# Zero matmuls added on TensorE before the normalised-activation transposes, the FFN accumulators and the output projection

A Trainium2 kernel in raw Bass, reviewed for correctness before it was run.

## The reference

~~~python
import jax
import jax.numpy as jnp
from jax import lax
import numpy as np
D_MODEL = 1024
BATCH = 1
SEQ = 256
DEPTH = 2
HEAD_DIM = 64
H_A = 4
H_B = 4
H_C = 8
D_MIX = (H_A + H_B + H_C) * HEAD_DIM
IDX_HEADS = 8
IDX_DIM = 64
TOPK_MAX = 256
DILATIONS = ((128, 1), (512, 4), (2048, 16))
Q_BLOCK = 128
D_FF = 2816
N_MOD = 9
IN_COLS = 3 * D_MIX + IDX_HEADS * IDX_DIM + IDX_DIM + IDX_HEADS
EPS = 1e-6
kernel_name = 'hybrid_dsa_stickbreak_dilated_macaron_adaln'
def rms_norm(x, gain):
    xf = x.astype(jnp.float32)
    y = xf * lax.rsqrt(jnp.mean(xf * xf, axis=-1, keepdims=True) + EPS)
    return (y * gain.astype(jnp.float32)).astype(x.dtype)
def modulate(h, shift, scale):
    return h * (1 + scale) + shift
def swiglu(h, w_gate, w_up, w_down):
    g = jnp.einsum('bsd,df->bsf', h, w_gate)
    u = jnp.einsum('bsd,df->bsf', h, w_up)
    return jnp.einsum('bsf,fd->bsd', jax.nn.silu(g) * u, w_down)
def alibi_slopes():
    n = H_A + H_C
    slopes = jnp.exp2(-8.0 * jnp.arange(1, n + 1, dtype=jnp.float32) / n)
    idx = np.arange(n)
    return slopes[idx[idx % 3 == 2]], slopes[idx[idx % 3 != 2]]
def to_blocks(a):
    b, s = a.shape[0], a.shape[1]
    return jnp.moveaxis(a.reshape(b, s // Q_BLOCK, Q_BLOCK, *a.shape[2:]), 1, 0)
def from_blocks(a):
    nb, b = a.shape[0], a.shape[1]
    return jnp.moveaxis(a, 0, 1).reshape(b, nb * Q_BLOCK, *a.shape[3:])
def dsa_attention(q, k, v, qi, ki, wi, slopes, topk):
    s_len = q.shape[1]
    kpos = jnp.arange(s_len)
    scale = HEAD_DIM ** -0.5
    idx_scale = (IDX_DIM ** -0.5) * (IDX_HEADS ** -0.5)
    def block(args):
        qb, qib, wib, t0 = args
        tpos = t0 + jnp.arange(Q_BLOCK)
        rel = jnp.einsum('bthe,bse->bhts', qib, ki).astype(jnp.float32)
        score = jnp.einsum('bth,bhts->bts', wib.astype(jnp.float32), jax.nn.relu(rel)) * idx_scale
        score = jnp.where(kpos[None, None, :] <= tpos[None, :, None], score, -jnp.inf)
        _, sel = lax.top_k(score, topk)
        kg = jax.vmap(lambda kk, ii: kk[ii])(k, sel)
        vg = jax.vmap(lambda vv, ii: vv[ii])(v, sel)
        dist = tpos[None, :, None] - sel
        logits = jnp.einsum('bthd,btkhd->bhtk', qb, kg).astype(jnp.float32) * scale
        logits = logits - slopes[None, :, None, None] * dist[:, None].astype(jnp.float32)
        logits = jnp.where((dist >= 0)[:, None], logits, -jnp.inf)
        p = jax.nn.softmax(logits, axis=-1).astype(v.dtype)
        return jnp.einsum('bhtk,btkhd->bthd', p, vg)
    nb = s_len // Q_BLOCK
    out = lax.map(block, (to_blocks(q), to_blocks(qi), to_blocks(wi), jnp.arange(nb) * Q_BLOCK))
    return from_blocks(out)
def stick_breaking_attention(q, k, v):
    s_len = q.shape[1]
    kpos = jnp.arange(s_len)
    scale = HEAD_DIM ** -0.5
    def block(args):
        qb, t0 = args
        tpos = t0 + jnp.arange(Q_BLOCK)
        z = jnp.einsum('bthd,bshd->bhts', qb, k).astype(jnp.float32) * scale
        strict = kpos[None, :] < tpos[:, None]
        log_1m = jnp.where(strict, jax.nn.log_sigmoid(-z), 0.0)
        log_stay = lax.cumsum(log_1m, axis=3, reverse=True) - log_1m
        a = jnp.where(strict, jnp.exp(jax.nn.log_sigmoid(z) + log_stay), 0.0)
        return jnp.einsum('bhts,bshd->bthd', a.astype(v.dtype), v)
    nb = s_len // Q_BLOCK
    out = lax.map(block, (to_blocks(q), jnp.arange(nb) * Q_BLOCK))
    return from_blocks(out)
def dilated_attention(q, k, v, slopes):
    s_len = q.shape[1]
    scale = HEAD_DIM ** -0.5
    def block(args):
        qb, t0 = args
        tpos = t0 + jnp.arange(Q_BLOCK)
        lses, outs = [], []
        for window, dil in DILATIONS:
            dist = jnp.arange(window // dil + 1) * dil
            kidx = tpos[:, None] - dist[None, :]
            valid = kidx >= 0
            kidx = jnp.maximum(kidx, 0)
            kg = k[:, kidx]
            vg = v[:, kidx]
            logits = jnp.einsum('bthd,btnhd->bhtn', qb, kg).astype(jnp.float32) * scale
            logits = logits - slopes[:, None, None] * dist.astype(jnp.float32)[None, None, :]
            logits = jnp.where(valid[None, None], logits, -jnp.inf)
            m = jnp.max(logits, axis=-1, keepdims=True)
            p = jnp.exp(logits - m)
            l = jnp.sum(p, axis=-1, keepdims=True)
            outs.append(jnp.einsum('bhtn,btnhd->bthd', (p / l).astype(v.dtype), vg))
            lses.append(m + jnp.log(l))
        w = jax.nn.softmax(jnp.stack(lses, axis=0), axis=0)
        w = jnp.transpose(w, (0, 1, 3, 2, 4)).astype(v.dtype)
        return sum(w[i] * outs[i] for i in range(len(DILATIONS)))
    nb = s_len // Q_BLOCK
    out = lax.map(block, (to_blocks(q), jnp.arange(nb) * Q_BLOCK))
    return from_blocks(out)
def token_mixing(h, w_in, qn_a, kn_a, qn_c, kn_c, g_out, w_out, slopes_a, slopes_c):
    b, s_len, _ = h.shape
    topk = min(TOPK_MAX, s_len // 4)
    proj = jnp.einsum('bsd,de->bse', h, w_in)
    sizes = [H_A * HEAD_DIM] * 3 + [IDX_HEADS * IDX_DIM, IDX_DIM, IDX_HEADS] + [H_B * HEAD_DIM] * 3 + [H_C * HEAD_DIM] * 3
    offsets = np.cumsum(sizes)[:-1].tolist()
    qa, ka, va, qi, ki, wi, qb, kb, vb, qc, kc, vc = jnp.split(proj, offsets, axis=-1)
    heads = lambda t, n: t.reshape(b, s_len, n, HEAD_DIM)
    o_a = dsa_attention(rms_norm(heads(qa, H_A), qn_a), rms_norm(heads(ka, H_A), kn_a), heads(va, H_A),
                        qi.reshape(b, s_len, IDX_HEADS, IDX_DIM), ki, wi, slopes_a, topk)
    o_b = stick_breaking_attention(heads(qb, H_B), heads(kb, H_B), heads(vb, H_B))
    o_c = dilated_attention(rms_norm(heads(qc, H_C), qn_c), rms_norm(heads(kc, H_C), kn_c), heads(vc, H_C), slopes_c)
    wa, wb = H_A * HEAD_DIM, H_B * HEAD_DIM
    g_a, g_b, g_c = jnp.split(g_out, [wa, wa + wb])
    y = jnp.concatenate([rms_norm(o_a.reshape(b, s_len, -1), g_a),
                         rms_norm(o_b.reshape(b, s_len, -1), g_b),
                         rms_norm(o_c.reshape(b, s_len, -1), g_c)], axis=-1)
    return jnp.einsum('bse,ed->bsd', y, w_out)
def setup_inputs(seed: int = 0) -> dict:
    key = jax.random.key(seed)
    ks = jax.random.split(key, 24)
    f32 = jnp.float32
    L, D = DEPTH, D_MODEL
    def nrm(k, shape, scale):
        return jax.random.normal(k, shape, f32) * scale
    def gain(k, shape):
        return 1.0 + 0.05 * jax.random.normal(k, shape, f32)
    return {
        'x': nrm(ks[0], (BATCH, SEQ, D), 1.0),
        'c': nrm(ks[1], (BATCH, D), 1.0),
        'w_ada': nrm(ks[2], (L, D, N_MOD * D), 0.5 * D ** -0.5),
        'b_ada': nrm(ks[3], (L, N_MOD * D), 0.02),
        'norm_ffn1': gain(ks[4], (L, D)),
        'w_gate1': nrm(ks[5], (L, D, D_FF), D ** -0.5),
        'w_up1': nrm(ks[6], (L, D, D_FF), D ** -0.5),
        'w_down1': nrm(ks[7], (L, D_FF, D), D_FF ** -0.5),
        'norm_mix': gain(ks[8], (L, D)),
        'w_in': nrm(ks[9], (L, D, IN_COLS), D ** -0.5),
        'qn_a': gain(ks[10], (L, HEAD_DIM)),
        'kn_a': gain(ks[11], (L, HEAD_DIM)),
        'qn_c': gain(ks[12], (L, HEAD_DIM)),
        'kn_c': gain(ks[13], (L, HEAD_DIM)),
        'g_out': gain(ks[14], (L, D_MIX)),
        'w_out': nrm(ks[15], (L, D_MIX, D), D_MIX ** -0.5),
        'norm_ffn2': gain(ks[16], (L, D)),
        'w_gate2': nrm(ks[17], (L, D, D_FF), D ** -0.5),
        'w_up2': nrm(ks[18], (L, D, D_FF), D ** -0.5),
        'w_down2': nrm(ks[19], (L, D_FF, D), D_FF ** -0.5),
    }
def reference(x, c, w_ada, b_ada, norm_ffn1, w_gate1, w_up1, w_down1, norm_mix, w_in, qn_a, kn_a, qn_c, kn_c,
              g_out, w_out, norm_ffn2, w_gate2, w_up2, w_down2):
    slopes_a, slopes_c = alibi_slopes()
    cond = jax.nn.silu(c)
    for l in range(DEPTH):
        mod = jnp.einsum('bd,de->be', cond, w_ada[l]) + b_ada[l]
        sh1, sc1, g1, sh2, sc2, g2, sh3, sc3, g3 = [m[:, None, :] for m in jnp.split(mod, N_MOD, axis=-1)]
        h = modulate(rms_norm(x, norm_ffn1[l]), sh1, sc1)
        x = x + 0.5 * g1 * swiglu(h, w_gate1[l], w_up1[l], w_down1[l])
        h = modulate(rms_norm(x, norm_mix[l]), sh2, sc2)
        x = x + g2 * token_mixing(h, w_in[l], qn_a[l], kn_a[l], qn_c[l], kn_c[l], g_out[l], w_out[l], slopes_a, slopes_c)
        h = modulate(rms_norm(x, norm_ffn2[l]), sh3, sc3)
        x = x + 0.5 * g3 * swiglu(h, w_gate2[l], w_up2[l], w_down2[l])
    return x
_drawn_inputs = setup_inputs
def setup_inputs(seed=0):
    import zlib
    import numpy as np
    out = dict(_drawn_inputs(seed))
    spreads = {}
    factors = {'norm_ffn1': 3.479,
     'qn_a': 6.543,
     'kn_a': 7.548,
     'qn_c': 5.5,
     'kn_c': 6.939,
     'norm_ffn2': 4.286}
    for name, (base, spread) in spreads.items():
        noise = np.random.default_rng([zlib.crc32(name.encode()), seed]).standard_normal(out[name].shape)
        drawn = base * np.exp(spread * noise) if base else spread * noise
        out[name] = jnp.asarray(drawn.astype(out[name].dtype))
    for name, factor in factors.items():
        out[name] = (out[name] * factor).astype(out[name].dtype)
    return out
~~~

## The kernel before

This version passed the check below.

Parts that the change does not touch are left out, as marked.

~~~python
from contextlib import ExitStack
import numpy as np
import concourse.bass as bass
from concourse import mybir
F32 = mybir.dt.float32
F32R = mybir.dt.float32r
BF16 = mybir.dt.bfloat16
I32 = mybir.dt.int32
ALU = mybir.AluOpType
ACT = mybir.ActivationFunctionType
AX_X = mybir.AxisListType.X
P = 128
HD = 64
H_A, H_B, H_C, H_I = 4, 4, 8, 8
DILATIONS = ((128, 1), (512, 4), (2048, 16))
EPS = 1e-6
NEG = -1e30
TAKEN = -3e38
CW = 256
NSLOT = 3
N_MOD = 9
GRP = 4
# ... lines 23 to 26 left out
def build(nc, x, c, w_ada, b_ada, norm_ffn1, w_gate1, w_up1, w_down1, norm_mix, w_in, qn_a, kn_a, qn_c, kn_c,
          g_out, w_out, norm_ffn2, w_gate2, w_up2, w_down2, out):
    _, S, D = x.shape
    L = w_in.shape[0]
    FF = w_gate1.shape[2]
    KT = D // P
    TT = S // P
    NF = FF // CW
    FT = FF // P
    HALF = 512
    TOPK = min(256, S // 4)
# ... lines 38 to 40 left out
    CHUNKS = [("qi", 0), ("qi", 1), ("ki", 0), ("kc", 0), ("qc", 0), ("vc", 0), ("kb", 0), ("qb", 0),
              ("kc", 1), ("qc", 1), ("ka", 0), ("qa", 0), ("vb", 0), ("vc", 1), ("va", 0)]
    NC = len(CHUNKS)
    NORMED = [n for n, (k, _) in enumerate(CHUNKS) if k in ("ka", "qa", "kc", "qc")]
    GAIN = {"qa": 0, "ka": 1, "qc": 2, "kc": 3}
    OUT_CHUNKS = [(0, 1), (1, 1), (2, 1), (3, 1), (4, 2), (6, 2)]
    U_FFN = (0, NF + NC // NSLOT + len(OUT_CHUNKS) // NSLOT)
    U_IN = NF
    U_OUT = NF + NC // NSLOT
    U_LAYER = U_FFN[1] + NF
    ADA_L = N_MOD * D // CW
    AHEAD = 2 * D // CW
    MID = ADA_L - 3 * NF
    CT = CW // P
    assert MID == 3 and KT * N_MOD == ADA_L * CT
    ADA_PRE = 2
    ADA_TURNS = (NF + 2 + NF, NF + 1)
# ... lines 58 to 64 left out
    with ctx:
        def sb(name, shape, dt=F32):
            return ctx.enter_context(nc.sbuf_tensor(name, shape, dt))
        def sem(name):
            return ctx.enter_context(nc.semaphore(name))
# ... lines 70 to 93 left out
        upper = sb("upper", [P, P])
        zero16 = sb("zero16", [P, P], BF16)
        LG = [sb(f"LG{k}", [P, 4 * S]) for k in range(2)]
        pT = sb("pT", [P, 3, GRP, P])
# ... lines 98 to 123 left out
        GATE_HELD = (0, 3 * D, 0)
        GATE_BIAS = (0, 1, 0)
        pre_ada = [ada[:, :, :, :]] + [raws[:, 0:2, :].rearrange("p a (k n) -> p a k n", k=KT), heads[:, :, :].rearrange("p (a k) n -> p a k n", a=2)] + [ada[:, :, :, :]]
        pre_acc = [acc[:, 0:2, :]] + [w.rearrange("p (a n) -> p a n", a=2) for w in (gate[:, 0:HALF], gate[:, HALF:D], eb[:, 0:HALF])]
        rows = vs[0:N_MOD + 4, :, :]
        score = acc
# ... lines 130 to 146 left out
        PS = [ctx.enter_context(nc.psum_tensor(f"bank{i}", [P, HALF], F32)) for i in range(8)]
        DB = PS[0:4]
        GB, UB0, UB1, SB_ = PS[4], PS[5], PS[6], PS[7]
        PROJ = [PS[0], PS[1], PS[7]]
        EVEN, ODD, SSB, TRB, PVB = PS[3], PS[4], PS[2], PS[5], PS[6]
        CUM = (PS[2], PS[0], PS[1])
# ... lines 153 to 211 left out
        PAIRS = ["rel0", "rel1", "rel2", "C00", "C01", "Z0", "Z1", "C10", "C11", "A0", "A1"]
        SOFT = ["C00", "C01", "C10", "C11", "A0", "A1"]
        TRS = [(s, b) for s in SOFT for b in range(int(s[-1]) + 1)]
        PVS = ["C00", "C01", "C10", "B0", "C11", "B1", "A0", "A1"]
        PAIR_READS = PAIRS[3:]
        TPB = ((PS[4], PS[5]), (PS[6], PS[7]))
        GATES = ((PS[4], PS[5]), (PS[2], PS[3]), (PS[4], PS[5]))
        LATE = ("A1",)
        LOGITS = [LG[0], LG[1], zf[:, GRP * (S + P):KT * S], LG[0], LG[1], eb]
        TR_BANK = [PS[7] if tr in (("C11", 1), ("A1", 0)) else TRB for tr in TRS]
        PV_BANK = [PS[2] if job in ("B0", "B1", "A1") else PVB for job in PVS]
        def last_in_bank(banks, n):
            return max([m + 1 for m in range(n) if banks[m] is banks[n]], default=0)
        def in_pair(job):
            return (PS[0], PS[1]) if job in LATE else (EVEN, ODD)
        def width(job):
            return P * (int(job[-1]) + 1)
# ... lines 229 to 242 left out
        MODC_PRE = 1
        MODC_L = 4
        ACC_L = NF + MID + NF
        NB = 3
        GROUPS = [H_A * HD, H_B * HD, H_C * HD]
        NN = 4 * TT
        NORM_AT = {0: 0, 1: 1, 3: 2, 2: 3}
        @block.sync
        def _(sp):
            sp.dma_start(cT[:, :], c.rearrange("b (k p) -> p (b k)", p=P), allow_slow_non_contiguous=True).then_inc(c_in, 16)
            sp.dma_start(rows[0:N_MOD, :, :], b_ada.rearrange("l (m d) -> m l d", d=D)).then_inc(rows_in, 16)
            for n, g in enumerate((norm_ffn1, norm_mix, norm_ffn2, g_out)):
                sp.dma_start(rows[N_MOD + n:N_MOD + n + 1, :, :], g.rearrange("(a l) d -> a l d", a=1)).then_inc(rows_in, 16)
            for n, g in enumerate((qn_a, kn_a, qn_c, kn_c)):
                for half in range(2):
                    sp.dma_start(qkg[half * HD:half * HD + HD, :, n], g.rearrange("l p -> p l"),
                                 allow_slow_non_contiguous=True).then_inc(gains_in, 16)
            sp.wait_ge(ada_full[0], 16)
            sp.dma_start(xs[:, :, :], x_v).then_inc(x_in, 16)
# ... lines 262 to 283 left out
            QA = CHUNKS.index(("qa", 0))
# ... lines 285 to 334 left out
        def _(act):
# ... lines 336 to 385 left out
            def ffn(l, which, after):
                with act.Fori(0, NF - 1) as i:
                    ffn_step(l, which, i, True, turn(l, U_FFN[which] + 1))
                ffn_step(l, which, NF - 1, False, turn(l, after))
                act.preload_act_table_set("natural_log_exp_and_others")
# ... lines 391 to 399 left out
            def evacuate(l, n):
                kind, part = CHUNKS[n]
                bank = PROJ[n % 3]
                act.wait_ge(proj_done, nth(l, NC, n + 1))
                if n in NORMED:
                    act.activation(sqr[:, :, :], bank[:, :].rearrange("p (a s) -> p a s", a=2), ACT.Square).then_inc(sq_ready, 1)
                    return
                both = bank[:, :].rearrange("p (a s) -> p a s", a=2)
                if kind == "qi":
                    last = act.activation(qk1[:, 2 * part:2 * part + 2, :], both, ACT.Copy)
                elif kind == "ki":
                    act.activation(kiT[:, :], bank[:, 0:S], ACT.Copy)
                    last = act.activation(wi[:, :, :], bank[:, S:S + TT * H_I].rearrange("p (t h) -> p t h", t=TT), ACT.Copy)
                elif kind in ("qb", "kb"):
                    last = act.activation((qbT if kind == "qb" else kbT)[:, :, :], both, ACT.Copy)
# ... lines 415 to 426 left out
            def rel_relu(l, j):
# ... lines 428 to 430 left out
                for odd in range(2):
                    last = act.activation(LG[j % 2][:, odd * HALF:(odd + 1) * HALF], (EVEN, ODD)[odd][:, :], ACT.Relu)
                last.then_inc(rel_read, 1)
            def exps(l, job):
# ... lines 435 to 519 left out
        def _(dve):
            for k in range(NSLOT):
                dve.sem_inc(split_done[k], 1)
            for k in range(2):
                dve.sem_inc(ada_used[k], 1)
            dve.memset(zero16[:, :], 0.0)
            dve.memset(ones[:, :], 1.0)
            dve.memset(heads1[:, :], 0.0)
# ... lines 528 to 562 left out
            def late_tables():
                dve.wait_ge(cols_done, 1)
                dve.tensor_copy(cols[:, :, :, :], PS[0][:, 0:L * KT * 13].rearrange("p (l k m) -> p l k m", l=L, k=KT))
                dve.wait_ge(x_in, 16)
                dve.sem_inc(x_ready, TT)
# ... lines 568 to 584 left out
            def weigh_mid(l, m):
                sums = acc[:, m:m + 1, :] if m < 2 else held[:, 0:CW].rearrange("p (a n) -> p a n", a=1)
                weigh_ada([ada_turn(l, m % 2, NF + m // 2 + 1)], [m % 2], sums)
            def read_modc(done, dst, bank):
                dve.wait_ge(modc_done, done)
                return dve.tensor_copy(dst, bank)
            def open_gate(l, n):
                dve.wait_ge(bias_full[GATE_BIAS[n]], 16 * (l + 1 if n == 1 else nth(l, 2, n // 2 + 1)))
                dve.wait_ge(gate_done, nth(l, NB, n + 1))
                for half in range(2):
                    cut = slice(half * HALF, (half + 1) * HALF)
                    last = dve.tensor_tensor(gate[:, cut], GATES[n][half][:, :], LG[GATE_BIAS[n]][:, cut], ALU.add)
                last.then_inc(gate_read, 1)
# ... lines 598 to 604 left out
            def refine(l, n, t, groups, counts):
# ... lines 606 to 614 left out
                src = xs if n < 3 else xn
                for cut, g in (((0, HALF), 0), ((HALF, D), 0)) if n < 3 else (((0, 256), 0), ((256, 512), 1), ((512, D), 2)):
                    last = dve.tensor_scalar(xn[:, t, cut[0]:cut[1]], src[:, t, cut[0]:cut[1]], rs[:, t, g:g + 1], tn[:, t, g:g + 1], ALU.mult, ALU.mult)
                    if cut[1] in (HALF, D):
                        last.then_inc(xn_ready, 1)
            def transposed(l, n, gain, shift):
                for t in range(TT):
                    dve.wait_ge(tp_done, nth(l, 4 * 2 * TT, (NORM_AT[n] * TT + t) * 2 + 2))
                    bank = TPB[t][1]
                    for k in range(4):
                        last = dve.tensor_scalar(hTf[:, 4 + k, t * P:(t + 1) * P], bank[:, k * P:(k + 1) * P], gain[:, 4 + k:5 + k],
                                                 None if shift is None else shift[:, 4 + k:5 + k], ALU.mult,
                                                 **({} if shift is None else {"op1": ALU.add}))
# ... lines 628 to 639 left out
            def boundary(l, n):
                for t in range(TT):
                    refine(l, n, t, 1, [D])
                    if n == 1 and t == 0:
                        modulation(l, 1, PS[6][:, 0:2 * KT])
                transposed(l, n, modA, modB)
            def residual(l, n):
# ... lines 647 to 649 left out
                for t in range(TT):
                    dve.wait_ge(d_done, nth(l, NB * TT, n * TT + t + 1))
                    for half in range(2):
                        cut = slice(half * HALF, (half + 1) * HALF)
                        dve.tensor_tensor(xn[:, t, cut], DB[2 * t + half][:, :], gate[:, cut], ALU.mult)
                    dve.drain()
                    if n == 1:
# ... lines 657 to 681 left out
            def ffn(l, which, after):
                with dve.Fori(0, NF - 1) as i:
                    ffn_step(l, which, i, True, turn(l, U_FFN[which] + 1))
                ffn_step(l, which, NF - 1, False, turn(l, after))
                residual(l, 2 * which)
# ... lines 687 to 703 left out
            def weigh(l, j):
# ... lines 705 to 709 left out
                for h in range(n_heads):
                    head = h + (4 if j == 2 else 0)
                    src = LG[j % 2][:, (h % 2) * HALF + (h // 2) * w:(h % 2) * HALF + (h // 2 + 1) * w]
                    if head == 0:
                        last = dve.tensor_scalar(sc, src, wi[:, t, 0:1], None, ALU.mult)
# ... lines 715 to 733 left out
            def logits(l, job):
# ... lines 735 to 740 left out
                if j >= 3:
                    dve.wait_ge(tr_done, nth(l, len(TRS), TRS.index((SOFT[j - 3], int(SOFT[j - 3][-1]))) + 1))
                for odd_, bank in enumerate((even, odd)):
                    last = dve.scalar_tensor_tensor(lg[:, odd_::2, :], bank[:, 0:2 * w].rearrange("p (h s) -> p h s", h=2), HD ** -0.5,
                                                    bias[:, odd_::2, S - w:S], ALU.mult, ALU.add)
                last.then_inc(pair_read, 1)
                dve.drain()
                if job[0] == "A":
                    t = int(job[-1])
                    dve.tensor_tensor(lg, lg, selb[:, t * P:t * P + w].unsqueeze(1).to_broadcast([P, GRP, w]), ALU.add)
                    dve.drain()
                dve.tensor_reduce(mx[:, j, :], lg, AX_X, ALU.max)
                dve.drain()
                dve.tensor_scalar(mx[:, j, :], mx[:, j, :], -1.0, None, ALU.mult).then_inc(logits_ready, 1)
            def read_out(l, job):
# ... lines 756 to 767 left out
                else:
                    dve.tensor_tensor(dst.rearrange("p (h d) -> p h d", h=GRP), src.rearrange("p (h d) -> p h d", h=GRP),
                                      rsm[:, j, :].unsqueeze(2).to_broadcast([P, GRP, HD]), ALU.mult).then_inc(o_read, 1)
            def stick_logits(l, st):
                z = (z0, z1)[st]
                w = S - st * P
                dve.wait_ge(pair_done, nth(l, len(PAIRS), PAIRS.index(f"Z{st}") + 1))
                for odd_, bank in enumerate((EVEN, ODD)):
                    last = dve.scalar_tensor_tensor(z[:, odd_::2, :], bank[:, 0:2 * w].rearrange("p (h s) -> p h s", h=2), HD ** -0.5,
                                                    strictT[:, 0:w].unsqueeze(1).to_broadcast([P, 2, w]), ALU.mult, ALU.add)
                last.then_inc(pair_read, 1)
            def softplus(l, st):
# ... lines 780 to 798 left out
            with dve.Fori(0, L) as l:
# ... lines 800 to 808 left out
                for n in range(NC + 1):
# ... lines 810 to 813 left out
                    if n == 0:
                        open_gate(l, 1)
                        off = 6 * KT
                        read_modc(MODC_PRE + nth(l, MODC_L, 2), modc[:, off:off + 12], PS[1][:, 0:12]).then_inc(modc_read, 1)
                    if n in (1, 2):
                        weigh_mid(l, n - 1)
# ... lines 820 to 841 left out
                        stick_logits(l, 1)
                        take_top(1, TOPK // 64)
                    if n == 11:
                        read_out(l, "C00")
                        softplus(l, 0)
                        take_top(1, TOPK // 32)
                        select(1)
                    if n == 12:
                        softplus(l, 1)
                        logits(l, "C10")
                    if n == 13:
                        read_out(l, "C01")
                        logits(l, "C11")
                    if n == 14:
                        logits(l, "A0")
                        minus_cum(l)
                        read_out(l, "C10")
                logits(l, "A1")
                read_out(l, "B0")
                read_out(l, "C11")
                read_out(l, "B1")
                first_out = lambda k: split_lo(k, turn(l, U_OUT), [(wlo[k][:, 0:D], raw[k][:, 0:D], whi[k][:, 0:D])])
                first_out(0)
                read_out(l, "A0")
                read_out(l, "A1")
                for t in range(TT):
                    refine(l, 3, t, 3, GROUPS)
                first_out(1)
                transposed(l, 3, colL[:, :, 12], None)
                first_out(2)
                for n in range(NSLOT, len(OUT_CHUNKS)):
                    k = n % NSLOT
                    nk = OUT_CHUNKS[n][1]
                    split_lo(k, turn(l, U_OUT + 1), [(wlo[k][:, 0:nk * D], raw[k][:, 0:nk * D], whi[k][:, 0:nk * D])])
                    if n == NSLOT:
                        weigh_mid(l, 2)
                split_lo(0, turn(l, U_FFN[1]))
                modulation(l, 2, modc[:, 6 * KT:8 * KT])
                residual(l, 1)
                boundary(l, 2)
                split_lo(1, turn(l, U_FFN[1]))
                ffn(l, 1, U_LAYER)
                read_modc(MODC_PRE + nth(l, MODC_L, 4), modc[:, N_MOD * KT:(N_MOD + 2) * KT], PS[6][:, 0:2 * KT])
        @block.tensor
        def _(pe):
            pe.wait_ge(tables, 1)
            pe.wait_ge(rows_in, 5 * 16)
            for l in range(L):
                for k in range(KT):
                    o = (l * KT + k) * 13
                    last = pe.transpose(PS[0][:, o:o + 13], rows[:, l, k * P:(k + 1) * P], ident[0:13, 0:13])
            last.then_inc(cols_done, 1)
            def three(ps, l_hi, l_lo, r_hi, r_lo, first, last):
                pe.matmul(ps, l_hi, r_hi, start=first, stop=False)
                pe.matmul(ps, l_hi, r_lo, start=False, stop=False)
                return pe.matmul(ps, l_lo, r_hi, start=False, stop=last)
            def sum_ada(ready, slots, bank, at_=0, sums=acc):
                pe.wait_ge(acc_ready, ready)
                for slot in slots:
                    for j in range(CT):
                        last = pe.matmul(bank[:, at_:at_ + 1], sums[:, slot, j * P:(j + 1) * P], ones[:, 0:1], start=True, stop=True)
                        at_ += 1
                return last
            def sum_held(ready, at_, count, bank):
                pe.wait_ge(acc_ready, ready)
                for j in range(count):
                    last = pe.matmul(bank[:, j:j + 1], held[:, at_ + j * P:at_ + (j + 1) * P], ones[:, 0:1], start=True, stop=True)
                last.then_inc(modc_done, 1)
            def spread_gate(l, n, *halves):
                pe.wait_ge(acc_ready, nth(l, ACC_L, AHEAD // 2 + (2, NF, NF + MID + 3)[n]))
                for half in halves:
                    at_ = GATE_HELD[n] + half * HALF
                    last = pe.matmul(GATES[n][half][:, :], ones[:, :], held[:, at_:at_ + HALF], start=True, stop=True)
                if halves[-1] == 1:
                    last.then_inc(gate_done, 1)
            def turn_h(l, n):
                for t in range(TT):
                    for half in range(2):
                        pe.wait_ge(xn_ready, nth(l, 2 * NN, (NORM_AT[n] * TT + t) * 2 + half + 1))
                        for k in range(4):
                            kk = half * 4 + k
                            last = pe.transpose(TPB[t][half][:, k * P:(k + 1) * P], xn[:, t, kk * P:(kk + 1) * P], ident[:, :])
                        last.then_inc(tp_done, 1)
            def wait_high(l, n, t=TT - 1):
                pe.wait_ge(hhi_ready, nth(l, NN, NORM_AT[n] * TT + t + 1))
            def wait_low(l, n, t=TT - 1):
                pe.wait_ge(h_ready, nth(l, NN, NORM_AT[n] * TT + t + 1))
            def by_high(l, n, ps, wh, wl):
                for k in range(KT):
                    pe.matmul(ps, wh[:, k, :], hhi[:, k, :], start=k == 0, stop=False)
                    pe.matmul(ps, wl[:, k, :], hhi[:, k, :], start=False, stop=False)
                wait_low(l, n)
                for k in range(KT):
                    last = pe.matmul(ps, wh[:, k, :], hlo[:, k, :], start=False, stop=k == KT - 1)
                return last
            def ffn_step(l, which, i, is_last):
                use = turn(l, U_FFN[which]) + i
                n = nth(l, 2 * NF, which * NF) + i
                pe.wait_ge(split_done[0], use + 2)
                wh, wl = chunk_cols(whi[0]), chunk_cols(wlo[0])
                for ft in range(2):
                    last = by_high(l, 2 * which, GB[:, ft * S:(ft + 1) * S], wh[:, :, ft * P:(ft + 1) * P], wl[:, :, ft * P:(ft + 1) * P])
                last.then_inc(g_done, 1)
                pe.wait_ge(split_done[1], use + 2)
                wh, wl = chunk_cols(whi[1]), chunk_cols(wlo[1])
                for ft in range(2):
                    for k in range(KT):
                        last = three((UB0, UB1)[ft][:, 0:S], wh[:, k, ft * P:(ft + 1) * P], wl[:, k, ft * P:(ft + 1) * P],
                                     hhi[:, k, :], hlo[:, k, :], k == 0, k == KT - 1)
                    last.then_inc(u_done, 1)
                if is_last:
                    pe.wait_ge(silu_ready, n + 1)
                    spread_gate(l, 2 * which, 0)
                def down(ft, t, close):
                    tok = slice(ft * S + t * P, ft * S + (t + 1) * P)
                    for half in range(2):
                        w = slice(ft * D + half * HALF, ft * D + (half + 1) * HALF)
                        last = three(DB[2 * t + half][:, :], guhi[:, tok], gulo[:, tok], whi[2][:, w], wlo[2][:, w], False, close)
                    return last
                pe.wait_ge(gulo_ready, n * 2 + 1)
                if is_last:
                    spread_gate(l, 2 * which, 1)
                    down(0, 0, False)
                else:
                    for t in range(TT):
                        down(0, t, False)
                pe.wait_ge(split_done[2], use + 2)
                pe.wait_ge(gulo_ready, n * 2 + 2)
                if is_last:
                    down(1, 0, True).then_inc(d_done, 1)
                    down(0, 1, False)
                    down(1, 1, True).then_inc(d_done, 1)
                else:
                    for t in range(TT):
                        down(1, t, False)
            def ffn(l, which):
                for b in range(4):
                    if b == 3:
                        wait_high(l, 2 * which)
                    pe.matmul(DB[b][:, :], zero16[:, :], zero16[:, :].unsqueeze(1).to_broadcast([P, HALF // P, P]), start=True, stop=False)
                with pe.Fori(0, NF - 1) as i:
                    ffn_step(l, which, i, False)
                ffn_step(l, which, NF - 1, True)
            def project(l, n):
                kind, part = CHUNKS[n]
                slot = n % NSLOT
                bank = PROJ[n % 3]
                pe.wait_ge(split_done[slot], turn(l, U_IN + n // NSLOT) + 2)
                if n >= 3:
                    if n - 3 in NORMED:
                        pe.wait_ge(proj_dve, nth(l, len(NORMED), NORMED.index(n - 3) + 1))
                    else:
                        pe.wait_ge(proj_act, nth(l, NC - len(NORMED), copied(n - 3)))
                elif n == 1:
                    pe.wait_ge(modc_read, l + 1)
                wh, wl = chunk_cols(whi[slot]), chunk_cols(wlo[slot])
                if kind[0] == "v":
                    for t in range(TT):
                        tok = slice(t * P, (t + 1) * P)
                        for k in range(KT):
                            last = three(bank[:, t * CW:(t + 1) * CW], hhi[:, k, tok], hlo[:, k, tok], wh[:, k, :], wl[:, k, :], k == 0, k == KT - 1)
                else:
                    for ct in range(1 if kind == "ki" else 2):
                        if n == 0:
                            last = by_high(l, 1, bank[:, ct * S:(ct + 1) * S], wh[:, :, ct * P:(ct + 1) * P], wl[:, :, ct * P:(ct + 1) * P])
                            continue
                        for k in range(KT):
                            cut = slice(ct * P, (ct + 1) * P)
                            last = three(bank[:, ct * S:(ct + 1) * S], wh[:, k, cut], wl[:, k, cut], hhi[:, k, :], hlo[:, k, :], k == 0, k == KT - 1)
                    if kind == "ki":
                        for t in range(TT):
                            tok = slice(t * P, (t + 1) * P)
                            for k in range(KT):
                                last = three(bank[:, S + t * H_I:S + (t + 1) * H_I], hhi[:, k, tok], hlo[:, k, tok],
                                             wh[:, k, P:P + H_I], wl[:, k, P:P + H_I], k == 0, k == KT - 1)
                last.then_inc(proj_done, 1)
            def sum_squares(l, n):
                j = NORMED.index(n)
                pe.wait_ge(sq_ready, nth(l, len(NORMED), j + 1))
                if j >= 1:
                    pe.wait_ge(rqk_ready, nth(l, len(NORMED), j))
                pe.matmul(SSB[:, :].rearrange("p (a s) -> p a s", a=2), heads1[:, :], sqr[:, :, :], start=True, stop=True).then_inc(ssq_done, 1)
            def pair(l, job, products):
                j = PAIRS.index(job)
                if job in LATE:
                    pe.wait_ge(zc_ready, nth(l, 3, 3))
                elif j >= 1:
                    if PAIRS[j - 1][:3] == "rel":
                        pe.wait_ge(rel_read, nth(l, 3, j))
                    else:
                        pe.wait_ge(pair_read, nth(l, 8, PAIR_READS.index(PAIRS[j - 1]) + 1))
                for n, (head, lhsT, rhs, w) in enumerate(products):
                    bank = in_pair(job)[head % 2]
                    last = pe.matmul(bank[:, (n // 2) * w:(n // 2 + 1) * w], lhsT, rhs, start=True, stop=True)
                last.then_inc(pair_done, 1)
            def head_rows(h):
                return slice((h % 2) * HD, (h % 2 + 1) * HD)
            def relevance(l, j):
                if j == 0:
                    pe.wait_ge(proj_act, nth(l, NC - len(NORMED), 3))
                t = 0 if j == 0 else 1
                tok = slice(t * P, (t + 1) * P)
                heads = {0: range(8), 1: range(4), 2: range(4, 8)}[j]
                w = P * (t + 1)
                pair(l, f"rel{j}", [(h, qk1[head_rows(h), h // 2, tok], kiT[head_rows(h), 0:w], w) for h in heads])
            def attend(l, job):
                t = int(job[-1])
                tok = slice(t * P, (t + 1) * P)
                w = width(job)
                if t == 0:
                    pe.wait_ge(proj_dve, nth(l, len(NORMED), {"C00": 2, "C10": 4, "A0": 6}[job]))
                if job[0] == "A":
# ... lines 1054 to 1063 left out
            def cumulate(l):
# ... lines 1065 to 1067 left out
                for j in range(2):
                    hs = slice(2 * j, 2 * j + 2)
                    both = CUM[j][:, :].rearrange("p (h s) -> p h s", h=2)
                    pe.matmul(both, upper[:, :], e0[:, hs, :], start=True, stop=False)
                    pe.matmul(both[:, :, P:S], ones[:, :], e1[:, hs, :], start=False, stop=True).then_inc(cum_done, 1)
                pe.matmul(CUM[2][:, :].rearrange("p (h s) -> p h s", h=4), upper[:, :], e1, start=True, stop=True).then_inc(cum_done, 1)
            def turn_probs(l, job, *blocks):
                j = SOFT.index(job)
# ... lines 1076 to 1081 left out
                    elif n:
                        pe.wait_ge(proj_act, nth(l, NC - len(NORMED), NC - len(NORMED)))
                    for h in range(GRP):
                        last = pe.transpose(TR_BANK[n][:, h * P:(h + 1) * P], lg[:, h, b * P:(b + 1) * P], ident[:, :])
                    last.then_inc(tr_done, 1)
            def values(l, job):
                t = int(job[-1])
                n = PVS.index(job)
                if job[0] == "B":
                    pe.wait_ge(a_ready, nth(l, 3, 3))
                    off = H_A * HD
                    probs = lambda b, h: z1[:, h, :] if b == 1 else z0[:, h, t * P:(t + 1) * P]
                else:
                    pe.wait_ge(pT_ready, nth(l, len(TRS), TRS.index((job, t)) + 1))
                    off = 0 if job[0] == "A" else (H_A + H_B) * HD + int(job[1]) * GRP * HD
                    probs = lambda b, h: pT[:, TRS.index((job, b)) % 3, h, :]
                if last_in_bank(PV_BANK, n):
                    pe.wait_ge(o_read, nth(l, len(PVS), last_in_bank(PV_BANK, n)))
                for h in range(GRP):
                    for b in range(t + 1):
                        last = pe.matmul(PV_BANK[n][:, h * HD:(h + 1) * HD], probs(b, h), vs[:, b, off + h * HD:off + (h + 1) * HD],
                                         start=(b == 0), stop=(b == t))
                last.then_inc(pv_done, 1)
            for n in range(AHEAD // 2):
                last = sum_ada(n + 1, [0, 1], SB_, n * 2 * CT, pre_acc[n])
            last.then_inc(modc_done, 1)
            with pe.Fori(0, L) as l:
                turn_h(l, 0)
                ffn(l, 0)
                sum_held(nth(l, ACC_L, AHEAD // 2 + 6), D, 2 * KT, PS[6])
                turn_h(l, 1)
                spread_gate(l, 1, 0, 1)
                sum_held(nth(l, ACC_L, AHEAD // 2 + NF), 4 * D, 12, PS[1])
                wait_high(l, 1)
                for n in range(NC):
                    project(l, n)
                    if n == 3:
                        pe.wait_ge(gate_read, nth(l, NB, 2))
                        for m in range(2):
                            last = sum_ada(nth(l, ACC_L, AHEAD // 2 + NF + m + 1), [m], PVB, m * CT)
                        last.then_inc(modc_done, 1)
                    if n in (3, 4, 5):
                        relevance(l, n - 3)
                    if n - 1 in NORMED:
                        sum_squares(l, n - 1)
                    if n in (6, 7):
                        attend(l, f"C0{n - 6}")
                    if n in (8, 9):
                        stick(l, n - 8)
                    if n == 9:
                        turn_probs(l, "C00", 0)
                    if n == 10:
                        values(l, "C00")
                        turn_probs(l, "C01", 0)
                    if n == 11:
                        attend(l, "C10")
                        turn_probs(l, "C01", 1)
                    if n == 12:
                        values(l, "C01")
                        attend(l, "C11")
                    if n == 13:
                        turn_probs(l, "C10", 0)
                        attend(l, "A0")
                        cumulate(l)
                values(l, "C10")
                attend(l, "A1")
                turn_probs(l, "C11", 0, 1)
                values(l, "B0")
                values(l, "C11")
                turn_probs(l, "A0", 0)
                values(l, "B1")
                values(l, "A0")
                turn_probs(l, "A1", 0, 1)
                values(l, "A1")
                turn_h(l, 3)
                for n, (k0, nk) in enumerate(OUT_CHUNKS):
                    slot = n % NSLOT
                    pe.wait_ge(split_done[slot], turn(l, U_OUT + n // NSLOT) + 2)
                    if n == 0:
                        for low in (False, True):
                            for t in range(TT):
                                (wait_low if low else wait_high)(l, 3, t)
                                tok = slice(t * P, (t + 1) * P)
                                for half in range(2):
                                    w = slice(half * HALF, (half + 1) * HALF)
                                    if low:
                                        last = pe.matmul(DB[2 * t + half][:, :], hlo[:, 0, tok], whi[slot][:, w], start=False, stop=False)
                                    else:
                                        pe.matmul(DB[2 * t + half][:, :], hhi[:, 0, tok], whi[slot][:, w], start=True, stop=False)
                                        pe.matmul(DB[2 * t + half][:, :], hhi[:, 0, tok], wlo[slot][:, w], start=False, stop=False)
                        last.then_inc(out_done, 1)
                        continue
                    for t in range(TT):
                        for k in range(nk):
                            kt = k0 + k
                            tok = slice(t * P, (t + 1) * P)
                            for half in range(2):
                                w = slice(k * D + half * HALF, k * D + (half + 1) * HALF)
                                last = three(DB[2 * t + half][:, :], hhi[:, kt, tok], hlo[:, kt, tok], whi[slot][:, w], wlo[slot][:, w],
                                             False, kt == KT - 1)
                        if n == len(OUT_CHUNKS) - 1:
                            last.then_inc(d_done, 1)
                    if n < len(OUT_CHUNKS) - 1:
                        last.then_inc(out_done, 1)
                turn_h(l, 2)
                ffn(l, 1)
                sum_held(nth(l, ACC_L, AHEAD // 2 + NF + MID + NF), D, 2 * KT, PS[6])
_INS = ['x', 'c', 'w_ada', 'b_ada', 'norm_ffn1', 'w_gate1', 'w_up1', 'w_down1', 'norm_mix', 'w_in', 'qn_a', 'kn_a',
        'qn_c', 'kn_c', 'g_out', 'w_out', 'norm_ffn2', 'w_gate2', 'w_up2', 'w_down2']
def kernel(**inputs):
    import numpy as _np
    import concourse.bacc as _bacc
    from concourse import mybir as _mybir
    from concourse.bass_utils import run_bass_kernel_spmd as _run
    nc = _bacc.Bacc("TRN2", target_bir_lowering=False, num_devices=1)
    arrays, args = {}, []
    for name in _INS:
        a = _np.ascontiguousarray(inputs[name])
        arrays[f"in_{name}_dram"] = a
        args.append(nc.dram_tensor(f"in_{name}_dram", a.shape, _mybir.dt.from_np(a.dtype), kind="ExternalInput").ap())
    shape = inputs["x"].shape
    args.append(nc.dram_tensor("out_0_dram", shape, _mybir.dt.float32, kind="ExternalOutput").ap())
    build(nc, *args)
    r = _run(nc, [arrays], core_ids=[0])
    return r.results[0]["out_0_dram"]
~~~

## The change

The change keeps TensorE active while it would otherwise wait at the layer's phase boundaries, so that its clock gate does not fall back to the cold rate. A helper `keep_running` issues a run of bf16 zero matmuls into a PSUM bank that is idle at that point. It runs before three of the four `turn_h` transposes, at the head of each `ffn`, and before the output projection. Nothing consumes these results, and the next real use of each bank opens with a fresh write.

~~~diff
--- before.py
+++ after.py
@@ -913,9 +913,14 @@
                     at_ = GATE_HELD[n] + half * HALF
                     last = pe.matmul(GATES[n][half][:, :], ones[:, :], held[:, at_:at_ + HALF], start=True, stop=True)
                 if halves[-1] == 1:
                     last.then_inc(gate_done, 1)
+            def keep_running(bank, count):
+                for _ in range(count):
+                    pe.matmul(bank[:, :], zero16[:, :], zero16[:, :].unsqueeze(1).to_broadcast([P, HALF // P, P]), start=True, stop=True)
             def turn_h(l, n):
+                if n:
+                    keep_running(PS[3] if n == 3 else PS[7], 12)
                 for t in range(TT):
                     for half in range(2):
                         pe.wait_ge(xn_ready, nth(l, 2 * NN, (NORM_AT[n] * TT + t) * 2 + half + 1))
                         for k in range(4):
@@ -974,8 +979,9 @@
                 else:
                     for t in range(TT):
                         down(1, t, False)
             def ffn(l, which):
+                keep_running(DB[0], 8)
                 for b in range(4):
                     if b == 3:
                         wait_high(l, 2 * which)
                     pe.matmul(DB[b][:, :], zero16[:, :], zero16[:, :].unsqueeze(1).to_broadcast([P, HALF // P, P]), start=True, stop=False)
@@ -1153,8 +1159,9 @@
                 values(l, "A0")
                 turn_probs(l, "A1", 0, 1)
                 values(l, "A1")
                 turn_h(l, 3)
+                keep_running(DB[0], 8)
                 for n, (k0, nk) in enumerate(OUT_CHUNKS):
                     slot = n % NSLOT
                     pe.wait_ge(split_done[slot], turn(l, U_OUT + n // NSLOT) + 2)
                     if n == 0:
~~~

## The check

The check is the build for the chip, then a run in the instruction-level simulator with its race detector on. The run must end, and the outputs must be finite and agree with the reference within bounds. The ways it can end:

A. it passes
B. a data race: two accesses to the same memory (SBUF, PSUM or DRAM) that nothing orders, a PSUM bank conflict among them
C. a semaphore race: a wait that different increments can meet, or an increment or clear that is not ordered with a wait and can change what the wait sees
D. deadlock or hang: instructions wait on each other for ever, whether the build finds the cycle, the simulator stops, or the run times out
E. NaN or inf turns up in an output or on the way
F. wrong values: finite, but they differ from the reference by more than the check allows
G. a read of memory that was never written or still holds another tile's data, or an access out of bounds
H. the build refuses the kernel: no space, an operand or instruction that the hardware rules do not allow, or a check of the builder such as low-precision accumulation
I. the chip stops the program with an error

## The review, before the run

The new matmuls carry no wait and no increment. Every semaphore count is therefore unchanged, and no new deadlock or semaphore race can arise. What they can break is PSUM: a bank still being read, or holding a live value, when the zeros arrive. Each call site is checked below.

**`turn_h(l, 3)`, bank `PS[3]`.** This place deserves the least trust, because the zeros precede the `xn_ready` waits.
- `PS[3]` is `EVEN`, `DB[3]` and `GATES[1][1]`. Its last attention writer is pair `A0`, since `in_pair` sends `A1` to `PS[0]`, `PS[1]`.
- DVE reads `A0` in `logits(l, "A0")`. PE has no direct wait on that `pair_read`, because the late pair waits `zc_ready` instead.
- The order still holds indirectly. DVE drains after the PSUM read and later raises `logits_ready`. The exponentials follow, and `turn_probs(l, "A0", 0)` consumes them. `values(l, "A0")` then waits for `pT_ready`. All of this precedes `turn_h(l, 3)`.
- The relu reads of `EVEN` were closed by `rel_read`. The gate read was closed by `pe.wait_ge(gate_read, nth(l, NB, 2))` at `n == 3`.

**`turn_h(l, 1)`, bank `PS[7]`.**
- The FFN uses `PS[0]` to `PS[6]` only: `DB`, `GB`, `UB0`, `UB1`, with gates in `PS[4]`, `PS[5]`. The silu result cannot live in `PS[7]`, since DVE takes only one PSUM tensor input and the up product already is one.
- The last use of `PS[7]` is `TPB[1][1]` from `turn_h(l, 0)`, read by DVE in `transposed`. `by_high` waits `wait_low(l, 0)` for `t = 1`, whose data comes after that read.
- The pre-loop sums in `SB_` were already overwritten by `turn_h(0, 0)` in the passing version.
- `sum_held` just before writes `PS[6]`, which `modulation(l, 1, PS[6]...)` still needs. `PS[6]` is not touched.

**`turn_h(l, 2)`, bank `PS[7]`.**
- The previous use is `turn_h(l, 3)`. `wait_low(l, 3, 1)` in output chunk 0 orders DVE's read of it.
- The `A1` transpose bank use is older, closed by `pT_ready` in `values(l, "A1")`.
- DVE may be inside `residual(l, 1)` at this moment, but that reads `DB`, which is `PS[0:4]`.

**`ffn`, bank `DB[0]`.** The existing zeroing of `DB[0]` already stood here with no wait before it; `wait_high` comes only at `b == 3`. The new matmuls need exactly the same ordering. Earlier residual reads, and the `cols` copy from `PS[0]` in the first trip, precede the `xn_ready` values that `turn_h` waited for.

**Before the output chunks, bank `PS[0]`.** `logits(l, "A1")` and the `CUM` reads of `PS[0]` precede the refine that raises `xn_ready`. `turn_h(l, 3)` has waited for all four of those increments. The first real write to `DB[0]` has `start=True`.

**Written bits and content.** Each zero matmul is `start=True, stop=True` over a whole bank. The following uses are transposes, `start=True` zeroing or `start=True` products. No accumulation group is open in any of these banks at the call, so no partial sum is lost. Same-engine rewrites of a bank stay in program order on TensorE, except between different row tiles, and the zero matmuls use all 128 rows.

**Operands and build.** The shape is the existing one: `zero16` as weights, a `[P, 4, P]` broadcast, and a 512-column fp32 output in one bank. `turn_h(l, 0)` skips the helper, so the first read of `zero16` stays at the same point in `ffn(0, 0)`, behind DVE's semaphores. `n` is a Python integer, so `if n:` is decided at build.

**Run length.** Each layer adds 3×12 + 2×8 + 8 = 60 matmuls, 120 in all, which cannot cause a timeout.

What remains is the chance that an omitted line reads `PS[3]` or `PS[7]` late.

A 93%, B 4%, C 0.5%, D 0.5%, E 0.3%, F 0.7%, G 0.3%, H 0.5%, I 0.2%.

Forecast: A

## The result

The version passed the check. It also gave the right result on a Trainium2 chip.

## An earlier try

An earlier version of this change failed with a data race:

~~~text
PsumBankConflict: PSUM bank conflict (core 0): DVE READ(bank7) and the earlier PE WRITE(bank7) both use PSUM bank 7, partitions 0-31, and nothing orders them: the earlier instruction is PE instruction #44 and engine DVE is only synchronized with PE instructions through #32. Two engines may not access one 2048-byte PSUM bank within the same 32-partition quadrant at the same time, reads included and whether or not their bytes overlap (here partitions 0-127 on PE and 0-127 on DVE): the bank is one single-ported RAM per partition and the hardware does not arbitrate. On trn2 the NEFF runs to completion and NRT reports TRAINIUM_NC_ERROR_TYPE_PSUM_COLLISION (NRT_EXEC_COMPLETED_WITH_ERR, code 1004), a colliding read can return corrupted data and a colliding Activation or DVE write is mostly dropped; measured for every pairing of a PE write, an Activation read or write and a DVE read or write in one block, clean across quadrants and across banks. Order the two with a semaphore wait, or put them on different banks. (neuron-cc's scheduler fences such pairs, in a pass concourse does not run; Tile serializes the accesses to each PSUM bank.)
[cut]
~~~

From that version to this one:

~~~diff
--- before.py
+++ after.py
@@ -912,19 +912,20 @@
                 for half in halves:
                     at_ = GATE_HELD[n] + half * HALF
                     last = pe.matmul(GATES[n][half][:, :], ones[:, :], held[:, at_:at_ + HALF], start=True, stop=True)
                 if halves[-1] == 1:
                     last.then_inc(gate_done, 1)
             def keep_running(bank, count):
                 for _ in range(count):
                     pe.matmul(bank[:, :], zero16[:, :], zero16[:, :].unsqueeze(1).to_broadcast([P, HALF // P, P]), start=True, stop=True)
             def turn_h(l, n):
-                keep_running(PS[3] if n == 3 else PS[7], 12)
+                if n:
+                    keep_running(PS[3] if n == 3 else PS[7], 12)
                 for t in range(TT):
                     for half in range(2):
                         pe.wait_ge(xn_ready, nth(l, 2 * NN, (NORM_AT[n] * TT + t) * 2 + half + 1))
                         for k in range(4):
                             kk = half * 4 + k
                             last = pe.transpose(TPB[t][half][:, k * P:(k + 1) * P], xn[:, t, kk * P:(kk + 1) * P], ident[:, :])
                         last.then_inc(tp_done, 1)
             def wait_high(l, n, t=TT - 1):
                 pe.wait_ge(hhi_ready, nth(l, NN, NORM_AT[n] * TT + t + 1))
~~~

## Which parts matter

Each of these was run through the same check:

- the change without its part at lines 978 to 978 (from `for b in range(4):`) of the kernel before: passed the check
- the change without its part at lines 1157 to 1157 (from `for n, (k0, nk) in enumerate(OUT_CHUNKS):`) of the kernel before: passed the check

## Why

The 120 added matmuls wait on nothing and signal nothing. They are safe only where every earlier access to their bank by another engine is already ordered before PE's current position. The earlier try shows the place where that failed.

**The guard `if n:`.** Without it, `turn_h(0, 0)` ran twelve zero matmuls into `PS[7]`.
- That bank is also `SB_`, where the pre-loop `sum_ada(n + 1, [0, 1], SB_, n * 2 * CT, pre_acc[n])` leaves its sums.
- PE's only hand-over to the reader is `last.then_inc(modc_done, 1)`. PE waits for nothing between that increment and the loop body.
- The numbers in the message fit, counting transposes and matmuls only. There are L·KT = 16 transposes and 4·4 = 16 sum matmuls, so the `modc_done` matmul is #32. The twelve zeros are #33 to #44.
- The message says DVE is synchronized "through #32" and that the conflicting write is "#44".
- The zeros would also have replaced the sums before DVE read them. That is inferred; the message reports only the conflict.

With the guard, the next PE write to `PS[7]` is a transpose behind `xn_ready`, as in the kernel that passed before.

**`PS[7]` before `turn_h(l, 1)`.** At this point DVE may still read the gate banks `PS[4]` and `PS[5]`, the accumulators `PS[0:4]`, and the `sum_held` result in `PS[6]`. `PS[7]` is the one bank left. Its reader in `transposed(l, 0, ...)` feeds the data that `wait_low(l, n)` in `by_high` waits for. Choosing `PS[6]` instead would have put zeros over the sums just written, with nothing ordering DVE's read first (not run).

**`PS[7]` before `turn_h(l, 2)`.** The last transposes there came from `turn_h(l, 3)`. Output chunk 0 runs `(wait_low if low else wait_high)(l, 3, t)` for both token tiles, which follows DVE's read.

**`PS[3]` before `turn_h(l, 3)`.** Its last attention use is pair `A0`, because `LATE` moves `A1` to `PS[0]`, `PS[1]`. The read in `logits(l, "A0")` precedes `logits_ready`. The probabilities made from it reach PE through `pT_ready` in `values(l, "A0")`. Choosing `PS[2]` would have overwritten the `A1` values that `values(l, "A1")` had just produced, with nothing ordering DVE's read-out first (not run).

**`DB[0]` at the head of `ffn`.** The old zeroing of `DB[0]` already stood there without a wait. Both rely on the four `xn_ready` waits in the `turn_h` before, which follow DVE's earlier reads of `PS[0]`. Moving the helper above `turn_h` could have met `residual` still reading `DB` (not run).

**`DB[0]` before the output chunks.** `turn_h(l, 3)` has just waited for all four increments of `refine(l, 3, ...)`. DVE issues those after `logits(l, "A1")`, its last read of `PS[0]`.

**Numbers.** Each helper matmul is `start=True, stop=True`. The next use of each bank is a transpose or opens with `start=True`, so no partial sum is lost.

The versions without the `ffn` part and without the output part also pass, so neither part is needed for correctness.

Not settled: the `turn_h` runs were not tried one by one. The FFN lines of ScalarE and DVE, and the lines that read `SB_`, are left out above, so the freedom of `PS[7]` there rests on the pass. No timing is shown.

## On a chip

This version also gave the right result on a Trainium2 chip, so correctness there is shown. Whether the zero matmuls hold the array at its fast clock is not shown: the Trainium skill's page "TensorE: Matmul & The Clock Gate" gives about 3.4 µs as the activity window, but no run above measures time.

## The review in hindsight

The forecast was right. The deciding step was to treat the helpers as unordered writes and look, bank by bank, for the semaphore that puts the last reader before them.

One omission is real. The review says "`turn_h(l, 0)` skips the helper, so the first read of `zero16` stays at the same point", which gives the guard a side reason. Its main work is to protect the pre-loop sums in `PS[7]`. The review had the fact at hand when it wrote that those sums "were already overwritten by `turn_h(0, 0)` in the passing version". It did not say that there the overwrite comes only after the `xn_ready` waits, whereas a helper would come before them. The line `GB, UB0, UB1, SB_ = PS[4], PS[5], PS[6], PS[7]` and the bare `last.then_inc(modc_done, 1)` show this without a run.

The argument that the silu result cannot live in `PS[7]` is indirect. It excludes one way of using the bank, and the pass closed the rest.

## What to carry to other kernels

When filler instructions are put ahead of a wait, list for their bank every earlier reader or writer on another engine, and find the wait already passed that covers it; the waits that follow do not help. Check the first trip of a loop on its own, because the bank may hold a result from before the loop under another name, as `SB_` and `PS[7]` do here. A dummy matmul counts as a real write: the Trainium skill's page "PSUM — Partial Sum Buffer" says two engines on one bank and quadrant at the same time collide whichever bytes they touch.
